# A change to a kernel

A Trainium2 kernel in raw Bass. Each change is traced through the code before it is run; then its result is given, and at the end why.

## The inputs

From the reference program:

~~~python
D_MODEL = 1024
BATCH = 1
SEQ = 256
DEPTH = 2
GRID_W = 64
CTX_LEN = 256
HEAD_DIM = 64
ATT_Q_HEADS = 8
ATT_KV_HEADS = 2
ATT_WINDOW = 128
ATT_BLOCK = 128
RET_HEADS = 4
RET_CHUNK = 128
RET_K_SCALE = HEAD_DIM ** -0.5
CONV_CH = 256
CONV_WIDTH = 31
ROPE_BASE = 10000.0
ROPE_FREQS = HEAD_DIM // 4
D_ATT = ATT_Q_HEADS * HEAD_DIM
D_RET = RET_HEADS * HEAD_DIM
D_MIX = D_ATT + D_RET + CONV_CH
ATT_KV_W = ATT_KV_HEADS * HEAD_DIM
C_ATT_K = 0
C_ATT_V = C_ATT_K + ATT_KV_W
C_RET_K = C_ATT_V + ATT_KV_W
C_RET_V = C_RET_K + D_RET
KV_COLS = C_RET_V + D_RET
C_ATT_Q = KV_COLS
C_RET_Q = C_ATT_Q + D_ATT
C_RET_G = C_RET_Q + D_RET
C_CONV = C_RET_G + D_RET
IN_COLS = C_CONV + 2 * CONV_CH
D_FF = 2816
N_EXPERTS = 8
TOP_K = 2
D_FF_EXPERT = 3584
N_DENSE = (DEPTH + 1) // 2
N_MOE = DEPTH // 2
EPS = 1e-6
NEG_INF = -1e30
kernel_name = 'hybrid_parallel_heads_dit_block'
~~~

The reference program's inputs, by name, type and shape:

~~~text
x: float32 [1, 256, 1024]
c: float32 [1, 1024]
ctx: float32 [1, 256, 1024]
c_ctx: float32 [1024]
ada_w: float32 [2, 1024, 6144]
ada_b: float32 [2, 6144]
norm1_w: float32 [2, 1024]
norm2_w: float32 [2, 1024]
w_in: float32 [2, 1024, 2304]
w_out: float32 [2, 1024, 1024]
q_norm_w: float32 [2, 64]
k_norm_w: float32 [2, 64]
attn_sink: float32 [2, 8]
ret_decay_f: float32 [2, 4]
ret_decay_b: float32 [2, 4]
ret_gn_w: float32 [2, 256]
conv_w: float32 [2, 31, 256]
conv_b: float32 [2, 256]
conv_ln_w: float32 [2, 256]
conv_ln_b: float32 [2, 256]
ffn_w_gate: float32 [1, 1024, 2816]
ffn_w_up: float32 [1, 1024, 2816]
ffn_w_down: float32 [1, 2816, 1024]
router_w: float32 [1, 1024, 8]
moe_w_gate: float32 [1, 8, 1024, 3584]
moe_w_up: float32 [1, 8, 1024, 3584]
moe_w_down: float32 [1, 8, 3584, 1024]
~~~

## The kernel

This version passes the check below. Parts that the changes do not touch are left out, as marked.

~~~python
from contextlib import ExitStack
import concourse.bass as bass
from concourse import mybir
ALU = mybir.AluOpType
ACT = mybir.ActivationFunctionType
AX = mybir.AxisListType
F32 = mybir.dt.float32
F32R = mybir.dt.float32r
I32 = mybir.dt.int32
P = 128
D_MODEL, SEQ, CTX_LEN, DEPTH = 1024, 256, 256, 2
HEAD_DIM, Q_HEADS, KV_HEADS, RET_HEADS = 64, 8, 2, 4
# ... lines 13 to 16 left out
KT = D_MODEL // P
TT = SEQ // P
NT = 2 * TT
C_K, C_V, C_RK, C_RV, C_Q, C_RQ, C_RG, C_CONV, IN_COLS = 0, 128, 256, 512, 768, 1280, 1536, 1792, 2304
# ... lines 21 to 25 left out
FF_TILES = D_FF // P
# ... lines 27 to 31 left out
HALF_FF = FF_TILES // 2
ADA_SLICES = 6 * D_MODEL // SLICE
# ... lines 34 to 62 left out
    tok = (np.arange(TT) * P)[None, :] + part[:, None]
# ... lines 64 to 86 left out
def build(nc, io, place):
    ctx = ExitStack()
    with ctx:
# ... lines 90 to 93 left out
        def phase(*tensors):
            guards = [nc.sbuf_tensor(name, [P, n], dt) for name, n, dt in tensors]
            handles = [g.__enter__() for g in guards]
            for g in reversed(guards):
                g.__exit__(None, None, None)
            return handles
        X = sb("X", [P, NT, D_MODEL])
        nconst = place["mask"][0]
        const = sb("const", [P, nconst])
        ada = sb("ada", [P, 48, 2])
        scl = sb("scl", [P, 2, KT, 2])
# ... lines 105 to 119 left out
        dtok = sb("dtok", [P, 2, TT, RET_HEADS, 2])
# ... lines 121 to 123 left out
        ssq = sb("ssq", [P, NT])
        rstd = sb("rstd", [P, NT])
# ... lines 126 to 149 left out
        ident = table("identity")
# ... lines 151 to 153 left out
        KB = 256
# ... lines 155 to 158 left out
        _, distance_t = phase(("gap_distance", 80 * KB, F32), ("distance", 4 * KB, F32))
        CBW = SEQ + CONV_WIDTH - 1
        (_, AD_t, CB_t, AKT, _, decay_t, SC_t, gb, PT_t, VW_t, hTr_t, proj_t, QK_t, RO_t, ST_t, mask_t) = phase(
            ("gap_ad", 16 * KB, F32), ("AD", 8 * KB, F32), ("CB", 4 * CBW + 4 + 4, F32), ("AKT", 2 * KB, F32),
            ("gap_decay", (64 - 24 - 2) * KB - (4 * CBW + 8), F32), ("decay", 8 * KB, F32), ("SC", 8 * KB, F32), ("gb", 8 * KB, F32),
            ("PT", 4 * KB, F32), ("VW", 4 * KB, F32), ("hTr", 32 * KB, F32R), ("proj", 28 * KB, F32),
            ("QK", 10 * KB, F32), ("RO", 4 * KB, F32), ("ST", 2 * KB, F32), ("mask", 4 * KB, F32))
        _, heads_t, _, hTf_t, _, xn_t = phase(
            ("gap_heads", 96 * KB, F32), ("heads", 16 * KB, F32), ("gap_hTf", 16 * KB, F32), ("hTf", 16 * KB, F32),
            ("gap_xn", 12 * KB, F32), ("xn", 16 * KB, F32))
        _, SG_t, YG_t, _, HFr_t, HF_t = phase(
            ("gap_sg", 88 * KB, F32), ("SG", 4 * KB, F32), ("YG", 4 * KB, F32), ("gap_hfr", 32 * KB, F32),
            ("HFr", 44 * KB, F32R), ("HF", 4 * KB, F32))
        _, XEr_t, HTr_t, SA_t, ACC_t, PA_t, XF_t, HE_t, SCAT_t, _, SGE_t, GBX, YS = phase(
# ... lines 173 to 178 stand in the diff
        row = [t[:, :] for t in row_t]
        ahead, behind = distance_t[:, 0:2 * SEQ], distance_t[:, 2 * SEQ:4 * SEQ]
        AD = AD_t[:, :].rearrange("p (h k) -> p h k", h=RET_HEADS)
        CB = CB_t[:, 0:4 * CBW].rearrange("p (c s n) -> p c s n", c=2, s=2)
        AKT = AKT[:, :]
        dec = decay_t[:, :]
        decay = dec.rearrange("p (h k) -> p h k", h=RET_HEADS)
        SC = SC_t[:, :].rearrange("p (b k) -> p b k", b=4)
        CA = gb[:, 0:1024].rearrange("p (c s n) -> p c s n", c=2, s=2)
# ... lines 188 to 190 left out
        VW = VW_t[:, :].rearrange("p (t h d e) -> p t h d e", t=TT, h=RET_HEADS, d=2)
        hTr = hTr_t[:, :].rearrange("p (two k c) -> p two k c", two=2, k=KT)
        hTr_f = hTr_t[:, :].bitcast(F32).rearrange("p (two k c) -> p two k c", two=2, k=KT)
        proj = proj_t[:, :].rearrange("p (t c) -> p t c", t=NT)
        QK = QK_t[:, :].rearrange("p (t h d) -> p t h d", t=NT, d=HEAD_DIM)
        CP = QK_t[:, 0:4 * SEQ].rearrange("p (b s n) -> p b s n", b=2, s=2)
        RO = RO_t[:, :].rearrange("p (t c) -> p t c", t=NT)
        ST = ST_t[:, :].rearrange("p (c n) -> p c n", c=2)
        mask = mask_t[:, :].rearrange("p (t k) -> p t k", t=TT)
        TMP = AD_t[:, 0:1280]
        AQT = heads_t[:, 0:2048].rearrange("p (r t n) -> p r t n", r=4, t=NT)
        RT = heads_t[:, 2048:4096].rearrange("p (b t n) -> p b t n", b=4, t=NT)
# ... lines 203 to 208 stand in the diff
        HFr = HFr_t[:, :].rearrange("p (two f n) -> p two f n", two=2, f=HALF_FF)
        HFr_f = HFr_t[:, :].bitcast(F32).rearrange("p (two f n) -> p two f n", two=2, f=HALF_FF)
        XEr = XEr_t[:, :].rearrange("p (b two k s) -> p b two k s", b=2, two=2, k=KT)
        XEr_f = XEr_t[:, :].bitcast(F32).rearrange("p (b two k s) -> p b two k s", b=2, two=2, k=KT)
# ... lines 213 to 217 left out
        XF = XF_t[:, :].rearrange("p (k s) -> p k s", k=KT)
        WR = XF_t[:, :].rearrange("p (b i s) -> p b i s", b=2, i=4)
# ... lines 220 to 229 left out
        h_hi, h_lo = sem("h_high_ready"), sem("h_low_ready")
# ... lines 231 to 235 left out
        v_full, v_done = sem("vector_bank_full"), sem("vector_bank_evacuated")
        a_full, a_done = sem("scalar_bank_full"), sem("scalar_bank_evacuated")
# ... lines 238 to 241 left out
        mod1_ready, mod2_ready = sem("first_modulation_ready"), sem("second_modulation_ready")
        sq_ready, rstd_ready, xn_ready = sem("squares_ready"), sem("rstd_ready"), sem("normalized_ready")
        x_ready = sem("residual_ready")
        dneg_ready, dln_ready = sem("decay_arg_ready"), sem("decay_ln_ready")
        dexp_in, dexp_out = sem("decay_exponents_ready"), sem("decay_exp_ready")
# ... lines 247 to 275 left out
            def after(s, n=1):
                seen[s] = seen.get(s, 0) + n
                eng.wait_ge(s, seen[s])
# ... lines 279 to 288 left out
        def cols(w, a, b, k0=0, k1=KT):
            return w[k0 * P:k1 * P, a:b].rearrange("(k p) n -> p k n", p=P)
        IN_SLICES = [(C_Q, C_RQ), (0, 384), (384, 768), (C_RQ, C_CONV), (C_CONV, IN_COLS)]
        HALVES = ((0, KT // 2), (KT // 2, KT))
        items = []
        first = {}
        ff_split = [(0, 4), (4, 8), (8, HALF_FF)]
# ... lines 296 to 315 left out
        for layer in range(DEPTH):
# ... lines 317 to 366 left out
        last_use = {}
        job = {}
        @block.tensor
        def _(pe):
# ... lines 371 to 373 left out
            def open_v(name=None):
                n = n_v[0]
                n_v[0] += 1
                turn_v[0] = (turn_v[0] + 1) % ring_v[0]
                b = VB[turn_v[0]]
                if turn_v[0] in user_v:
                    pe.wait_ge(v_done, user_v[turn_v[0]] + 1)
                user_v[turn_v[0]] = n
                v_bank.append(b)
                if name:
                    job[name] = n
                return b
            def open_a(name=None):
                n = n_a[0]
                n_a[0] += 1
                if n >= len(AB):
                    pe.wait_ge(a_done, n - len(AB) + 1)
                if name:
                    job[name] = n
                return AB[n % len(AB)]
            def next_item():
                n = n_i[0]
                n_i[0] += 1
                _, k, width, _, s = items[n]
                pe.wait_ge(lo_ready, n + 1)
                hi, lo = (parts[:, s, i, 0:k * width].rearrange("p (k n) -> p k n", k=k) for i in range(2))
                return n, hi, lo
            def part_used(n, mm):
                n_u[0] += 1
                mm.then_inc(slot_used, 1)
                last_use[n] = (slot_used, n_u[0])
            def three(out, st, mv, start, stop):
                nc.tensor.matmul(out, st[0], mv[0], start=start, stop=False)
                nc.tensor.matmul(out, st[0], mv[1], start=False, stop=False)
                return nc.tensor.matmul(out, st[1], mv[0], start=False, stop=stop)
            n_h = [0]
            def ada_product():
# ... lines 411 to 414 left out
                _, s, half, r = adas[n]
# ... lines 416 to 423 left out
            def fold_rows(group):
# ... lines 425 to 427 left out
                bias = table("bias_mixed" if group == 1 else "bias_same")[0:2 * ADA_SLICES, c0:c1]
# ... lines 429 to 437 left out
            def turn_normalized(streams, first_chunk=0, last_chunk=KT, credits=False):
                signals = [down_half, down_done] * CREDIT if credits else []
                if first_chunk == 0:
                    after(xn_ready, TT * len(streams))
                for kp, s in [(kp, s) for kp in range(KT // 2) for s in streams][first_chunk:last_chunk]:
                    b = open_v(("normalized", n_norm[0], kp, s)) if s == 0 else open_a(("normalized", n_norm[0], kp, s))
                    for kk in range(2):
                        for t in range(TT):
                            k = 2 * kp + kk
                            mm = nc.tensor.transpose(b[:, (kk * TT + t) * P:(kk * TT + t + 1) * P],
                                                     xn[:, s * TT + t, k * P:(k + 1) * P], ident)
                            if signals and not (kk and t == TT - 1):
                                mm.then_inc(signals.pop(), 1)
# ... lines 451 to 456 stand in the diff
                    outs = [(open_v if t % 2 == 0 else open_a)(("in", layer, a, t)) for t in tiles]
# ... lines 458 to 465 stand in the diff
                                           (hi[:, k - k0, :], lo[:, k - k0, :]), k == 0, k == KT - 1)
                            if k1 == KT:
                                mm.then_inc(v_full if t % 2 == 0 else a_full, 1)
                        if k0 == 0:
                            part_used(n, mm)
                    last_use[n] = (a_full, n_a[0])
                cols_ = (SEQ + CTX_LEN) if layer == 0 else SEQ
                outs = [(ct, half, open_a(("conv_gate", layer, ct)) if half else open_v(("conv_value", layer, ct))) for ct in range(2) for half in (1, 0)]
                for k0, k1 in HALVES:
                    n, hi, lo = next_item()
                    for ct, half, b in outs:
# ... lines 477 to 480 left out
                        if k1 == KT:
                            mm.then_inc(a_full if half else v_full, 1)
# ... lines 483 to 485 left out
            def turn_heads(layer):
# ... lines 487 to 490 left out
                mm.then_inc(v_full, 1)
                pe.wait_ge(a_done, n_a[0])
# ... lines 493 to 627 left out
            def project_out(layer):
                pe.wait_ge(v_done, n_v[0])
                pe.wait_ge(a_done, n_a[0])
                for half in range(2):
                    outs = [open_v() for _ in tiles_of(layer)]
                    for k0, k1 in HALVES:
                        n, hi, lo = next_item()
                        for t in tiles_of(layer):
                            tok = slice(t * P, (t + 1) * P)
# ... lines 637 to 639 left out
                            if k1 == KT:
                                mm.then_inc(v_full, 1)
# ... lines 642 to 645 left out
            def dense_ffn():
                for p0 in range(0, FF_TILES, HALF_FF):
                    for f in range(p0, p0 + HALF_FF):
                        n, hi, lo = next_item()
                        for half in range(2):
                            b = open_a(("gate", f)) if half == 0 else open_v(("up", f))
                            c0 = half * P
                            for k in range(KT):
                                if f == 0 and half == 0 and k % (KT // 2) == 0:
                                    after(h_lo, KT // 2)
                                mm = three(b[:, :], (hi[:, k, c0:c0 + P], lo[:, k, c0:c0 + P]),
                                           (hTr[:, 0, k, :], hTr[:, 1, k, :]), k == 0, k == KT - 1)
                            mm.then_inc(a_full if half == 0 else v_full, 1)
                        last_use[n] = (v_full, n_v[0])
                    if p0 == 0:
                        spread_gate(5, (0, 1))
                        pe.wait_ge(a_done, n_a[0])
# ... lines 663 to 669 stand in the diff
                            for f in range(f0, f1):
                                for t in range(NT):
                                    tok = slice(t * P, (t + 1) * P)
                                    mm = three(outs[t][:, :], (HFr[:, 0, f, tok], HFr[:, 1, f, tok]),
                                               (hi[:, f - f0, :], lo[:, f - f0, :]), f == 0, f == HALF_FF - 1)
                                    if f == HALF_FF - 1:
                                        mm.then_inc(v_full, 1)
                            if f1 < HALF_FF:
# ... lines 678 to 683 stand in the diff
                pe.wait_ge(v_done, n_v[0] - 1)
                for t in range(TT):
                    for k in range(KT):
                        mm = nc.tensor.matmul(b[:, t * N_EXPERTS:(t + 1) * N_EXPERTS], hTf[:, k, t * P:(t + 1) * P],
                                              routw[:, k, :],
                                              start=(k == 0), stop=(k == KT - 1))
                mm.then_inc(v_full, 1)
# ... lines 691 to 693 left out
                nc.tensor.matmul(b[:, 0:8], table("before"), chosen[:, 0, :], start=True, stop=True)
                nc.tensor.matmul(b[:, 8:16], table("ones"), chosen[:, 0, :], start=True, stop=False)
                nc.tensor.matmul(b[:, 8:16], table("before"), chosen[:, 1, :], start=False, stop=True)
                nc.tensor.matmul(b[:, 16:24], table("ones"), chosen[:, 0, :], start=True, stop=False)
                nc.tensor.matmul(b[:, 16:24], table("ones"), chosen[:, 1, :], start=False, stop=True).then_inc(v_full, 1)
            def scatter_matrices(part):
                for e in range(0, N_EXPERTS, 2):
# ... lines 701 to 706 left out
                    mm.then_inc(v_full, 1)
            def experts(part):
                G, U, Y, T, M = bank[0], bank[1], bank[2:4], bank[4:6], bank[6:8]
# ... lines 710 to 729 left out
                def pair(i, opening):
# ... lines 731 to 750 left out
                    def down(g, n):
                        pe.wait_ge(ht_ready, i * PAIR_SLICES + (s0 + g + 1))
                        for half in range(2):
                            hi, lo = (v.rearrange("p (j h) n -> p j h n", h=2) for v in weights(n + half))
# ... lines 755 to 782 left out
                pe.wait_ge(v_done, n_v[0])
                pe.wait_ge(a_done, n_a[0])
# ... lines 785 to 792 left out
            for layer in range(DEPTH):
                streams = (0, 1) if layer == 0 else (0,)
                if layer == 0:
                    after(cond_ready)
                    for _ in range(2 * EARLY - 2):
                        ada_product()
                    turn_normalized((0, 1), 0, KT - 1)
                    for _ in range(2):
                        ada_product()
                    after(bias_in, 16)
# ... lines 803 to 810 stand in the diff
                states()
                retention(layer)
                attention(layer)
                turn_conv(layer)
# ... lines 815 to 831 left out
        def _(sp):
# ... lines 833 to 835 left out
            sp.dma_start(X[:, 0:TT, :], io["x"].rearrange("b (t p) n -> p (b t) n", p=P)).then_inc(x_in, 16)
            sp.dma_start(X[:, TT:NT, :], io["ctx"].rearrange("b (t p) n -> p (b t) n", p=P)).then_inc(x_in, 16)
# ... lines 838 to 840 left out
            for is_ada, n in order_in:
# ... lines 842 to 849 left out
                srcs, k, width, _, _ = items[n]
# ... lines 851 to 885 left out
        def _(act):
# ... lines 887 to 889 left out
            def take():
                n = n_a[0]
                n_a[0] += 1
                act.wait_ge(a_full, n + 1)
                return AB[n % len(AB)]
# ... lines 895 to 897 left out
            def split_to(stop):
                while n_hi[0] < stop:
                    n = n_hi[0]
                    n_hi[0] += 1
                    _, k, width, r, s = items[n]
                    act.wait_ge(raw_loaded[r], 16 * split_loaded[n])
                    if holders[s] is not None:
                        act.wait_ge(*last_use[holders[s]])
                    if n == first["ffn"] + 2:
                        act.wait_ge(v_full, job[("mixed", 0)])
                    holders[s] = n
                    nc.scalar.activation(parts[:, s, 0, 0:k * width], raw[:, r, 0:k * width], ACT.Copy).then_inc(hi_ready, 1)
            def small_loads(layer):
# ... lines 911 to 916 left out
                for dst, src in ((qkw[:, 0, :], "q_norm_w"), (qkw[:, 1, :], "k_norm_w"), (sink[:, :], "attn_sink"),
                                 (dlog[:, 0, :], "ret_decay_f"), (dlog[:, 1, :], "ret_decay_b"),
                                 (gnw[:, :], "ret_gn_w"), (lnw[:, :], "conv_ln_w"), (lnb[:, :], "conv_ln_b")):
                    src = io[src][layer]
                    act.dma_start(dst, src.unsqueeze(0).broadcast_to([P, src.shape[0]])).then_inc(small_in, 16)
# ... lines 922 to 932 stand in the diff
                    for kk in range(2):
                        k = 2 * kp + kk
                        ins = nc.scalar.activation(hTf[:, k, SEQ:2 * SEQ], b[:, kk * SEQ:(kk + 1) * SEQ], ACT.Identity,
                                                   bias=ada[:, 3 * which * KT + k, 1:2], scale=scl[:, which, k, 1:2])
                    ins.then_inc(a_done, 1)
                    for s, done in ((0, v_done), (1, a_done)):
                        act.wait_ge(done, job[("normalized", n_norm[0], kp, s)] + 1)
# ... lines 940 to 945 stand in the diff
                for s in streams:
                    for half in range(2):
                        copy_out(rows[:, s, half * 512:(half + 1) * 512], take()[:, :])
            def attention(layer, base):
                its = [(t, r, g) for t in tiles_of(layer) for r in range(4) for g in range(2)]
                for n in range(len(its) + 2):
                    if n < len(its):
                        t, r, g = its[n]
                        head, turn = g * 4 + r, (n // 8) % 2
                        k0 = 0 if t < TT else SEQ
                        after(negm_ready)
                        nc.scalar.activation(SC[:, n % 4, k0:], SC[:, n % 4, k0:], ACT.Exp, bias=negm[:, turn, head:head + 1],
                                             scale=HEAD_DIM ** -0.5, accum_out=rsum[:, turn, head:head + 1]).then_inc(exp_ready, 1)
                        if n % 8 == 7:
                            after(sarg_ready)
                            nc.scalar.activation(esink[:, turn, :], esink[:, turn, :], ACT.Exp).then_inc(esink_ready, 1)
                    if n >= 2:
                        m = n - 2
                        k0 = 0 if its[m][0] < TT else SEQ
# ... lines 965 to 976 left out
            def experts(part):
                G, T, M = bank[0], bank[4:6], bank[6]
                s0, j0 = part * N_EXPERTS * EF_SLICES, part * GATHERS
                def gathered(i, j):
                    act.wait_ge(gather_full, i * 4 + (2 * (j0 + j) + 1))
                    for k in range(4):
                        ins = nc.scalar.activation(XF[:, k, :], M[:, k * P:(k + 1) * P], ACT.Identity,
                                                   bias=ada[:, 3 * KT + k, 0:1], scale=scl[:, 1, k, 0:1])
# ... lines 985 to 1020 left out
            for layer in range(DEPTH):
                tiles = tiles_of(layer)
                nt = len(tiles)
                if layer == 0:
                    small_loads(0)
                    act.wait_ge(c_in, 32)
                    after(cond_clear)
                    nc.scalar.activation(cond[:, :, COND_PAD:COND_PAD + 2], cload[:, :, :].rearrange("p s k -> p k s"), ACT.Silu)\
# ... lines 1029 to 1035 stand in the diff
                    act.dma_start(distance_t[:, :], io["shape_tables"][:, a:a + 2 * n]).then_inc(distance_in, 16)
                after(dneg_ready)
                step(nc.scalar.activation(dln[:, :, :], dneg[:, :, :], ACT.Exp))
# ... lines 1039 to 1051 stand in the diff
                    split_to(W + 2 * s + 4)
                split_to(W + 10)
                ncol = SEQ * (2 if layer == 0 else 1)
                for ct in range(2):
                    nc.scalar.activation(SC[:, ct, 0:ncol], take()[:, 0:ncol], ACT.Sigmoid).then_inc(a_done, 1)
                act.wait_ge(v_done, job[("in", layer, C_RQ, tiles[-1] - 1)] + 1)
                act.wait_ge(a_done, job[("in", layer, C_RQ, tiles[-1])] + 1)
# ... lines 1059 to 1069 left out
                for t in tiles:
                    for half in range(2):
                        n = job[("mix", layer, t, half)]
                        act.wait_ge(v_full, n + 1)
                        nc.scalar.activation(hTr[:, 0, 4 * half:4 * half + 4, t * P:(t + 1) * P],
                                             v_bank[n][:, :].rearrange("p (k n) -> p k n", k=4), ACT.Copy).then_inc(mix_hi, 1)
# ... lines 1076 to 1080 left out
                if layer == 0:
# ... lines 1082 to 1084 left out
                    def hidden_high(f):
                        act.wait_ge(v_done, job[("up", f)] + 1)
                        nc.scalar.activation(HFr[:, 0, f % HALF_FF, :], HF[:, f % 2, :], ACT.Copy).then_inc(ff_hi, 1)
                    for p0 in range(0, FF_TILES, HALF_FF):
                        for f in range(p0, p0 + HALF_FF):
                            b = take()
                            if f >= 2:
                                act.wait_ge(v_done, job[("up", f - 2)] + 1)
                            nc.scalar.activation(SG[:, f % 2, :], b[:, :], ACT.Silu).then_inc(a_done, 1)
                            if f > p0:
                                hidden_high(f - 1)
                            n += 1
                            split_to(n)
                        hidden_high(p0 + HALF_FF - 1)
# ... lines 1099 to 1105 stand in the diff
            nc.scalar.activation(best[:, 3, :], best[:, 2, :], ACT.Exp).then_inc(lexp_out, 1)
            gate_rows(GBX[:, :].rearrange("p (s n) -> p s n", s=1), (0,))
            experts(0)
            after(most_ready)
            over = act.value_load(mosti[0:1, 0:1], min_val=0, max_val=SEQ)
# ... lines 1111 to 1115 left out
        def _(pool):
# ... lines 1117 to 1121 left out
            def root_squares(nt):
                for t in range(nt):
                    after(sq_ready)
                    rsqrt(rstd[:, t:t + 1], lnt[:, t:t + 1], ssq[:, t:t + 1], 1.0 / D_MODEL).then_inc(rstd_ready, 1)
            step(nc.gpsimd.memset(nhalf[:, :], -0.5))
            for layer in range(DEPTH):
                nt = len(tiles_of(layer))
# ... lines 1129 to 1134 stand in the diff
                    after(qss_ready)
                    rsqrt(qrs[:, t, lo:], qst[:, t, lo:], qss[:, t, lo:], 1.0 / HEAD_DIM).then_inc(qrs_ready, 1)
                after(dexp_out, 2)
                pool.wait_ge(v_done, job[("in", layer, 384, 2)] + 1)
                pool.wait_ge(a_done, job[("in", layer, 384, 3)] + 1)
                for t in range(TT):
                    val = proj[:, TT + t, C_RV:C_RV + 256].rearrange("p (h e) -> p h e", h=RET_HEADS)
                    for d in range(2):
                        ins = nc.gpsimd.tensor_tensor(VW[:, t, :, d, :], val,
                                                      dtok[:, 0, t, :, d].unsqueeze(2).broadcast_to([P, RET_HEADS, HEAD_DIM]),
                                                      ALU.mult)
                    ins.then_inc(vw_ready, 1)
                pool.wait_ge(v_done, job[("conv_value", layer, 1)] + 1)
                pool.wait_ge(v_done, job[("taps", layer)] + 1)
                ns = nt // TT
                pool.wait_ge(att_read, 1 + layer * (NT + 1))
                for k in range(CONV_WIDTH):
                    src, acc = CB[:, 1, 0:ns, k:k + SEQ], CA[:, 1, 0:ns, :]
# ... lines 1153 to 1162 left out
                    nc.gpsimd.tensor_tensor(acc, acc, prod, ALU.add).then_inc(pool_tap, 1)
# ... lines 1164 to 1170 left out
        def _(dve):
            after = counter(dve)
            step = stepper(dve, v_step)
            n_v = [0]
            x_count = [0]
            n_lo = [0]
            def split_to(stop):
                while n_lo[0] < stop:
                    n = n_lo[0]
                    n_lo[0] += 1
                    _, k, width, r, s = items[n]
                    dve.wait_ge(hi_ready, n + 1)
                    nc.vector.tensor_tensor(parts[:, s, 1, 0:k * width], raw[:, r, 0:k * width], parts_f[:, s, 0, 0:k * width],
                                            ALU.subtract).then_inc(lo_ready, 1)
            def take():
                n = n_v[0]
                n_v[0] += 1
                dve.wait_ge(v_full, n + 1)
                return v_bank[n]
            def emptied():
                dve.wait_ge(v_done, n_v[0])
            def tt(out, a, b, op):
                return nc.vector.tensor_tensor(out, a, b, op)
            def copy_out(out, src):
                nc.vector.tensor_copy(out, src).then_inc(v_done, 1)
# ... lines 1196 to 1206 left out
                after(vectors_full)
                step(nc.vector.tensor_copy(vcols[:, :], OB[:, 96:96 + 2 * KT + 2]))
            def scale_columns(which, ready, n):
                c = (1 + 3 * which) * KT
                nc.vector.scalar_tensor_tensor(scl[:, which, :, :], ada[:, c:c + KT, :], 1.0,
# ... lines 1212 to 1221 stand in the diff
                        after(h_hi)
                        k, c = slice(2 * kp, 2 * kp + 2), slice(s * SEQ, (s + 1) * SEQ)
                        tt(hTr[:, 1, k, c], hTf[:, k, c], hTr_f[:, 0, k, c], ALU.subtract).then_inc(h_lo, 1)
                for kp in range(KT // 2):
                    b = take()
                    for kk in range(2):
                        k = 2 * kp + kk
                        ins = nc.vector.tensor_scalar(hTf[:, k, 0:SEQ], b[:, kk * SEQ:(kk + 1) * SEQ], scl[:, which, k, 0:1],
                                                      ada[:, 3 * which * KT + k, 0:1], ALU.mult, ALU.add)
                    ins.then_inc(v_done, 1)
                    if streams and kp:
# ... lines 1233 to 1238 stand in the diff
                step(tt(dneg[:, :, :], dmin[:, :, :], dln[:, :, :], ALU.subtract))
                for h in range(RET_HEADS):
                    ins = nc.vector.tensor_scalar(decay[:, h, :], ahead, dneg[:, h, 0:1], None, ALU.mult)
                step(ins)
                for h in range(RET_HEADS):
                    nc.vector.scalar_tensor_tensor(decay[:, h, :], behind, dneg[:, h, 1:2], decay[:, h, :], ALU.mult, ALU.add)
                for h in range(RET_HEADS):
                    ins = tt(dtok[:, :, :, h, :].rearrange("p w t d -> p (w t) d"), expo,
                             dneg[:, h, :].unsqueeze(1).broadcast_to([P, 4, 2]), ALU.mult)
                ins.then_inc(dexp_in, 1)
            def head_squares(layer, t):
                if t % 2:
                    dve.wait_ge(a_done, job[("in", layer, 0, t)] + 1)
                lo = 8
                sq = AD_t[:, 1280 * (t % 2):1280 * (t % 2) + 640]
                if t in tiles_of(layer):
                    lo = 0
# ... lines 1256 to 1259 left out
                nc.vector.tensor_reduce(qss[:, t, lo:], sq[:, 64 * lo:640].rearrange("p (h d) -> p h d", d=HEAD_DIM),
                                        AX.X, ALU.add).then_inc(qss_ready, 1)
            def head_norm(layer, t):
# ... lines 1263 to 1272 left out
                if t < TT:
# ... lines 1274 to 1278 left out
                    for half in range(2):
                        ins = tt(b_[:, :, :, 16 * half:16 * half + 16], q4[:, :, :, 16 - 16 * half:32 - 16 * half],
# ... lines 1281 to 1284 left out
                dve.wait_ge(qk_ready, NT * layer + t + 1)
            def projections(layer):
                W = first["in", layer]
                for n, (a, b_) in enumerate(IN_SLICES[:-1]):
                    split_to(W + 2 * n + 3)
# ... lines 1290 to 1296 stand in the diff
                        for t in range(t0, t0 + TT):
                            head_squares(layer, t)
                        head_norm(layer, t0)
                        split_to(W + 2 * n + 5)
# ... lines 1301 to 1304 left out
                for ct in range(2):
                    b = take()
                    dve.wait_ge(a_done, job[("conv_gate", layer, ct)] + 1)
                    tt(CB[:, ct, 0:ns, CONV_WIDTH // 2:CONV_WIDTH // 2 + SEQ], b[:, 0:ns * SEQ].rearrange("p (s n) -> p s n", s=ns),
                       SC[:, ct, 0:ns * SEQ].rearrange("p (s n) -> p s n", s=ns), ALU.mult).then_inc(v_done, 1)
            def retention(layer, base):
                tiles = tiles_of(layer)
# ... lines 1312 to 1336 left out
                for d in range(2):
                    for t in range(TT):
                        out = RO[:, t, :].rearrange("p (h n) -> p h n", h=RET_HEADS)
                        ins = tt(out, out, cross[:, t, d:8:2, :], ALU.add)
# ... lines 1341 to 1433 left out
            def add_gated(half, t, last):
                s = t // TT
                y = YG[:, t % 2, :]
                x = X[:, t, half * 512:(half + 1) * 512]
                tt(y, take()[:, :], GB[:, s, half * 512:(half + 1) * 512], ALU.mult).then_inc(v_done, 1)
                emptied()
                ins = tt(x, x, y, ALU.add)
                if last:
                    ins.then_inc(x_ready, 1)
                    x_count[0] += 1
# ... lines 1444 to 1500 left out
            def experts(part):
                U, Y, T, M = bank[1], bank[2:4], bank[4:6], bank[6:8]
# ... lines 1503 to 1573 left out
            for layer in range(DEPTH):
                tiles = tiles_of(layer)
                layer_negm = 0 if layer == 0 else 8 * NT
                if layer == 0:
                    after(small_in, 16 * N_SMALL)
                nc.vector.tensor_scalar(nsink[:, :], sink[:, :], -1.0, None, ALU.mult)
                logit = dlog[:, :, :].rearrange("p d h -> p h d")
# ... lines 1581 to 1595 stand in the diff
                att_base += NT + 8 * len(tiles)
                conv_norm(layer)
                for t in tiles:
                    for half in range(2):
                        k = slice(4 * half, 4 * half + 4)
                        tok = slice(t * P, (t + 1) * P)
                        b = take()
                        after(mix_hi)
                        tt(hTr[:, 1, k, tok], b[:, :].rearrange("p (k n) -> p k n", k=4), hTr_f[:, 0, k, tok], ALU.subtract)\
                            .then_inc(v_done, 1)
# ... lines 1606 to 1614 left out
                dve.wait_ge(x_ready, x_count[0])
                scale_tokens(tiles)
                modulate(1, (0, 1) if layer == 0 else ())
                if layer == 0:
                    n = first["ffn"] + 3
                    def hidden_low(f):
                        after(ff_hi)
                        tt(HFr[:, 1, f % HALF_FF, :], HF[:, f % 2, :], HFr_f[:, 0, f % HALF_FF, :], ALU.subtract).then_inc(ff_lo, 1)
                    for p0 in range(0, FF_TILES, HALF_FF):
                        for f in range(p0, p0 + HALF_FF):
                            b = take()
                            dve.wait_ge(a_done, job[("gate", f)] + 1)
                            if f >= 2:
                                dve.wait_ge(ff_lo, f - 1)
                            tt(HF[:, f % 2, :], b[:, :], SG[:, f % 2, :], ALU.mult).then_inc(v_done, 1)
                            if f > p0:
                                hidden_low(f - 1)
                            n += 1
                            split_to(n)
                        hidden_low(p0 + HALF_FF - 1)
                        if p0:
# ... lines 1636 to 1648 stand in the diff
            route()
            place_tokens(0)
            nc.vector.memset(ACC_t[:, :], 0.0).then_inc(scatter_read, 1)
            experts(0)
            dve.wait_ge(most_ready, 1)
# ... lines 1654 to 1659 left out
            for t in range(TT):
                step(tt(ACC[:, t, :], ACC[:, t, :], GBX[:, :], ALU.mult))
                tt(X[:, t, :], X[:, t, :], ACC[:, t, :], ALU.add).then_inc(out_ready, 1)
# ... lines 1663 to 1665 left out
def kernel(**inputs):
# ... lines 1667 to 1673 left out
    for name in _INS + ['shape_tables']:
        a = tables if name == 'shape_tables' else _np.ascontiguousarray(inputs[name])
        arrays[f"in_{name}_dram"] = a
        io[name] = nc.dram_tensor(f"in_{name}_dram", a.shape, _mybir.dt.from_np(a.dtype), kind="ExternalInput").ap()
    io["out"] = nc.dram_tensor("out_0_dram", (1, SEQ, D_MODEL), _mybir.dt.float32, kind="ExternalOutput").ap()
# ... lines 1679 to 1681 left out
~~~

## The check

Each version is built for the chip and then run in the instruction-level simulator with its race detector on. The run must end, and the outputs must be finite and agree with the reference within bounds. A version can fail by a data race, a semaphore race, a deadlock, NaN or inf, wrong values, a read of memory that it has not written, or a refusal by the build. The simulator fills memory that was never written with NaN and refuses most reads of bytes that still belong to an earlier tile.

## Change 1, to the kernel above

~~~diff
--- before.py
+++ after.py
@@ -173,6 +173,9 @@
             ("gap_e", 96 * KB, F32), ("XEr", 16 * KB, F32R), ("HTr", 8 * KB, F32R), ("SA", 8 * KB, F32),
             ("ACC", 8 * KB, F32), ("PA", 9 * KB, F32), ("XF", 4 * KB, F32), ("HE", 4 * KB, F32),
             ("SCAT", 2 * KB, F32), ("gap_e2", 9 * KB, F32), ("SGE", 4 * KB, F32), ("GBX", 4 * KB, F32), ("YS", 4 * KB, F32))
+        _, xnx_t = phase(("gap_xnx", 24 * KB, F32), ("xnx", 8 * KB, F32))
+        _, hx0_t, _, hx1_t = phase(("gap_hx0", 88 * KB, F32), ("hx0", 4 * KB, F32), ("gap_hx1", 80 * KB, F32), ("hx1", 4 * KB, F32))
+        _, hxc_t = phase(("gap_hxc", 72 * KB, F32), ("hxc", 8 * KB, F32))
         raw = raw_t[:, :].rearrange("p (s n) -> p s n", s=RAW)
         parts = parts_t[:, :].rearrange("p (s two n) -> p s two n", s=PARTS, two=2)
         parts_f = parts_t[:, :].bitcast(F32).rearrange("p (s two n) -> p s two n", s=PARTS, two=2)
@@ -203,6 +206,9 @@
         CV = AD_t[:, 0:1024].rearrange("p (t c) -> p t c", t=NT)
         hTf = hTf_t[:, :].rearrange("p (k c) -> p k c", k=KT)
         xn = xn_t[:, :].rearrange("p (t c) -> p t c", t=NT)
+        xnx = xnx_t[:, :].rearrange("p (t c) -> p t c", t=TT)
+        hx = [t[:, :].rearrange("p (k c) -> p k c", k=KT // 2) for t in (hx0_t, hx1_t)]
+        hxc = hxc_t[:, :].rearrange("p (k c) -> p k c", k=KT)
         SG = SG_t[:, :].rearrange("p (b n) -> p b n", b=2)
         YG = YG_t[:, :].rearrange("p (b n) -> p b n", b=2)
         HF = HF_t[:, :].rearrange("p (b n) -> p b n", b=2)
@@ -451,6 +457,17 @@
                     mm.then_inc(v_full if s == 0 else a_full, 1)
                 if last_chunk >= len(streams) * KT // 2:
                     n_norm[0] += 1
+            def turn_stream(s):
+                after(xn_ready, TT)
+                for kp in range(KT // 2):
+                    name = ("stream", s, kp)
+                    b = open_v(name) if s else open_a(name)
+                    for kk in range(2):
+                        for t in range(TT):
+                            k = 2 * kp + kk
+                            src = xn[:, TT + t, k * P:(k + 1) * P] if s else xnx[:, t, k * P:(k + 1) * P]
+                            mm = nc.tensor.transpose(b[:, (kk * TT + t) * P:(kk * TT + t + 1) * P], src, ident)
+                    mm.then_inc(v_full if s else a_full, 1)
             def project_in(layer):
                 for a, b_ in IN_SLICES[:-1]:
                     tiles = range(NT) if layer == 0 or b_ <= C_Q else range(TT)
@@ -458,8 +475,12 @@
                     for k0, k1 in HALVES:
                         n, hi, lo = next_item()
                         if a == C_Q:
-                            after(h_lo, KT // 2)
+                            after(h_lo, KT // 4 if layer else KT // 2)
                         for t in tiles:
+                            if layer and t == TT and a == 0 and k0 == 0:
+                                after(h_lo, KT // 2)
+                            if layer and t == 1 and a == C_Q and k0:
+                                turn_stream(1)
                             tok = slice(t * P, (t + 1) * P)
                             for k in range(k0, k1):
                                 mm = three(outs[t][:, 0:b_ - a], (hTr[:, 0, k, tok], hTr[:, 1, k, tok]),
@@ -663,7 +684,7 @@
                     after(ff_lo, HALF_FF)
                     if p0:
                         turn_vectors()
-                    for half in range(2):
+                    for half in range(2 if p0 == 0 else 1):
                         outs = [open_v() for _ in range(NT)]
                         for f0, f1 in ff_split:
                             n, hi, lo = next_item()
@@ -678,6 +699,25 @@
                                 part_used(n, mm)
                             else:
                                 last_use[n] = (v_full, n_v[0])
+                held = []
+                for s in range(2):
+                    outs = [open_v() for _ in range(TT)]
+                    for j, (f0, f1) in enumerate(ff_split):
+                        if s == 0:
+                            held.append(next_item())
+                        n, hi, lo = held[j]
+                        if s and f1 == HALF_FF:
+                            turn_stream(0)
+                        for f in range(f0, f1):
+                            for t in range(TT):
+                                tok = slice((s * TT + t) * P, (s * TT + t + 1) * P)
+                                mm = three(outs[t][:, :], (HFr[:, 0, f, tok], HFr[:, 1, f, tok]),
+                                           (hi[:, f - f0, :], lo[:, f - f0, :]), f == 0, f == HALF_FF - 1)
+                                if f == HALF_FF - 1:
+                                    mm.then_inc(v_full, 1)
+                        if s and f1 < HALF_FF:
+                            part_used(n, mm)
+                    last_use[n] = (v_full, n_v[0])
             def routing():
                 b = open_v()
                 after(router_in, 16)
@@ -803,8 +843,6 @@
                     fold_rows(0)
                     turn_vectors()
                     turn_normalized((0, 1), KT - 1, KT)
-                else:
-                    turn_normalized((0, 1))
                 project_in(layer)
                 turn_heads(layer)
                 turn_qk(layer)
@@ -922,11 +960,12 @@
             def mask_load():
                 a, n = place["mask"]
                 act.dma_start(mask_t[:, :], io["shape_tables"][:, a:a + n]).then_inc(mask_in, 16)
-            def squares(tiles, x_in_tiles=True):
+            def squares(tiles, x_in_tiles=True, early=False):
                 for t in tiles:
                     if x_in_tiles:
                         after(x_ready)
-                    nc.scalar.activation(xn[:, t, :], X[:, t, :], ACT.Square, accum_out=ssq[:, t:t + 1]).then_inc(sq_ready, 1)
+                    junk = xnx[:, t, :] if early else xn[:, t, :]
+                    nc.scalar.activation(junk, X[:, t, :], ACT.Square, accum_out=ssq[:, t:t + 1]).then_inc(sq_ready, 1)
             def modulate(which):
                 for kp in range(KT // 2):
                     b = take()
@@ -940,6 +979,22 @@
                         k, c = slice(2 * kp, 2 * kp + 2), slice(s * SEQ, (s + 1) * SEQ)
                         nc.scalar.activation(hTr[:, 0, k, c], hTf[:, k, c], ACT.Copy).then_inc(h_hi, 1)
                 n_norm[0] += 1
+            def modulate_first():
+                for kp in range(KT // 2):
+                    b = take()
+                    for kk in range(2):
+                        k = 2 * kp + kk
+                        ins = nc.scalar.activation(hx[k // 4][:, k % 4, :], b[:, kk * SEQ:(kk + 1) * SEQ], ACT.Identity,
+                                                   bias=ada[:, k, 0:1], scale=scl[:, 0, k, 0:1])
+                    ins.then_inc(a_done, 1)
+                    act.wait_ge(a_done, job[("stream", 0, kp)] + 1)
+                    k = slice(2 * kp, 2 * kp + 2)
+                    nc.scalar.activation(hTr[:, 0, k, 0:SEQ], hx[kp // 2][:, 2 * (kp % 2):2 * (kp % 2) + 2, :], ACT.Copy).then_inc(h_hi, 1)
+            def context_high():
+                for kp in range(KT // 2):
+                    act.wait_ge(v_done, job[("stream", 1, kp)] + 1)
+                    k = slice(2 * kp, 2 * kp + 2)
+                    nc.scalar.activation(hTr[:, 0, k, SEQ:], hxc[:, k, :], ACT.Copy).then_inc(h_hi, 1)
             def copy_out(out, src):
                 nc.scalar.activation(out, src, ACT.Copy).then_inc(a_done, 1)
             def gate_rows(rows, streams):
@@ -1029,7 +1084,7 @@
                         .then_inc(cond_ready, 1)
                     mask_load()
                     act.wait_ge(x_in, 32)
-                squares(range(NT), x_in_tiles=layer > 0)
+                squares(range(TT if layer else 0, NT), x_in_tiles=layer > 0)
                 if layer:
                     mask_load()
                     a, n = place["ahead"]
@@ -1039,13 +1094,21 @@
                 nc.scalar.activation(dln[:, :, :], dln[:, :, :], ACT.Ln, bias=1.0).then_inc(dln_ready, 1)
                 W = first["in", layer]
                 split_to(W + 2)
-                after(mod1_ready)
-                modulate(0)
-                after(dexp_in)
-                nc.scalar.activation(decay, decay, ACT.Exp).then_inc(dexp_out, 1)
-                nc.scalar.activation(dtok[:, :, :, :, :], dtok[:, :, :, :, :], ACT.Exp).then_inc(dexp_out, 1)
+                if layer == 0:
+                    after(mod1_ready)
+                    modulate(0)
+                def decay_factors():
+                    after(dexp_in)
+                    nc.scalar.activation(decay, decay, ACT.Exp).then_inc(dexp_out, 1)
+                    nc.scalar.activation(dtok[:, :, :, :, :], dtok[:, :, :, :, :], ACT.Exp).then_inc(dexp_out, 1)
+                if layer == 0:
+                    decay_factors()
                 for s, (a, b_) in enumerate(IN_SLICES[:-1]):
                     split_to(W + 2 * s + 3)
+                    if layer and s == 0:
+                        context_high()
+                    if layer and s == 1:
+                        decay_factors()
                     for t in (range(NT) if layer == 0 or b_ <= C_Q else range(TT)):
                         if t % 2:
                             copy_out(proj[:, t, a:b_], take()[:, 0:b_ - a])
@@ -1099,7 +1162,12 @@
                         if p0 == 0:
                             gate_rows(GB, (0, 1))
                         n += 2 * len(ff_split)
-                        split_to(min(n, first["in", 1] + 2))
+                        split_to(min(n, first["in", 1]))
+                    squares(range(TT), early=True)
+                    split_to(first["in", 1] + 1)
+                    after(mod1_ready)
+                    modulate_first()
+                    split_to(first["in", 1] + 2)
             for n in range(PARTS):
                 split_expert(0, n, 0)
             after(lexp_in)
@@ -1129,6 +1197,8 @@
                 root_squares(NT)
                 pool.wait_ge(mod1_ready, layer + 1)
                 pool.wait_ge(lo_ready, first["in", layer])
+                if layer:
+                    pool.wait_ge(a_done, job[("stream", 0, KT // 2 - 1)] + 1)
                 nc.gpsimd.memset(CB, 0.0).then_inc(pad_ready, 1)
                 for t in range(NT):
                     lo = 0 if t in tiles_of(layer) else 8
@@ -1212,10 +1282,11 @@
                                                vcols[:, which * KT:(which + 1) * KT].unsqueeze(2).broadcast_to([P, KT, 2]),
                                                ALU.add, ALU.mult).then_inc(ready, 1)
                 dve.wait_ge(ready, n)
-            def scale_tokens(tiles):
+            def scale_tokens(tiles, early=False):
                 for t in tiles:
                     after(rstd_ready)
-                    nc.vector.tensor_scalar(xn[:, t, :], X[:, t, :], rstd[:, t:t + 1], None, ALU.mult).then_inc(xn_ready, 1)
+                    out = xnx[:, t, :] if early else xn[:, t, :]
+                    nc.vector.tensor_scalar(out, X[:, t, :], rstd[:, t:t + 1], None, ALU.mult).then_inc(xn_ready, 1)
             def modulate(which, streams):
                 def low(kp):
                     for s in streams:
@@ -1233,6 +1304,27 @@
                         low(kp - 1)
                 if streams:
                     low(KT // 2 - 1)
+            def first_low():
+                for kp in range(KT // 2):
+                    after(h_hi)
+                    k = slice(2 * kp, 2 * kp + 2)
+                    tt(hTr[:, 1, k, 0:SEQ], hx[kp // 2][:, 2 * (kp % 2):2 * (kp % 2) + 2, :], hTr_f[:, 0, k, 0:SEQ], ALU.subtract)\
+                        .then_inc(h_lo, 1)
+            def modulate_context():
+                def low(kp):
+                    after(h_hi)
+                    k = slice(2 * kp, 2 * kp + 2)
+                    tt(hTr[:, 1, k, SEQ:], hxc[:, k, :], hTr_f[:, 0, k, SEQ:], ALU.subtract).then_inc(h_lo, 1)
+                for kp in range(KT // 2):
+                    b = take()
+                    for kk in range(2):
+                        k = 2 * kp + kk
+                        ins = nc.vector.tensor_scalar(hxc[:, k, :], b[:, kk * SEQ:(kk + 1) * SEQ], scl[:, 0, k, 1:2],
+                                                      ada[:, k, 1:2], ALU.mult, ALU.add)
+                    ins.then_inc(v_done, 1)
+                    if kp:
+                        low(kp - 1)
+                low(KT // 2 - 1)
             def decay_arguments():
                 after(dln_ready)
                 after(distance_in, 16)
@@ -1290,7 +1382,11 @@
                     for t in (range(NT) if layer == 0 or b_ <= C_Q else range(TT)):
                         if t % 2 == 0:
                             copy_out(proj[:, t, a:b_], take()[:, 0:b_ - a])
+                    if layer and n == 0:
+                        modulate_context()
                     split_to(W + 2 * n + 4)
+                    if layer and n == 0:
+                        decay_arguments()
                     if n in (1, 2):
                         emptied()
                         t0 = (n - 1) * TT
@@ -1581,15 +1677,16 @@
                 nc.vector.tensor_scalar(dmin[:, :, :], logit, 0.0, None, ALU.min)
                 nc.vector.scalar_tensor_tensor(dneg[:, :, :], logit, -1.0, logit, ALU.mult, ALU.min)\
                     .then_inc(dneg_ready, 1)
-                scale_tokens(range(NT))
+                scale_tokens(range(TT if layer else 0, NT))
                 if layer == 0:
                     ada_rows(0)
                     vectors()
                     ada_columns(0)
                     scale_columns(0, mod1_ready, 1)
                 split_to(first["in", layer] + 2)
-                modulate(0, (0, 1))
-                decay_arguments()
+                if layer == 0:
+                    modulate(0, (0, 1))
+                    decay_arguments()
                 projections(layer)
                 retention(layer, att_base + NT)
                 attention(layer, att_base + NT)
@@ -1636,13 +1733,21 @@
                             after(small_in, 16 * N_SMALL)
                             vectors()
                             scale_columns(0, mod1_ready, 2)
-                        for half in range(2):
+                        for half in range(2 if p0 == 0 else 1):
                             for j in range(len(ff_split)):
                                 if j == len(ff_split) - 1:
                                     for t in tiles:
-                                        add_gated(half, t, p0 > 0 and half == 1)
+                                        add_gated(half, t, False)
                                 n += 1
-                                split_to(min(n, first["in", 1] + 2))
+                                split_to(min(n, first["in", 1]))
+                    for t in range(TT):
+                        add_gated(1, t, True)
+                    dve.wait_ge(x_ready, x_count[0])
+                    scale_tokens(range(TT), early=True)
+                    split_to(first["in", 1] + 1)
+                    first_low()
+                    for t in range(TT, NT):
+                        add_gated(1, t, True)
                     dve.wait_ge(x_ready, x_count[0])
             for n in range(PARTS):
                 split_expert(0, n, 0)
~~~

### Trace

**Step 1. Hunks in order.**
- Phases: xnx is at 24–32 KB, hx0 at 88–92, hx1 at 172–176 and hxc at 72–80. Views: xnx is 2×1024, each hx is 4×256, hxc is 8×256.
- PE `turn_stream(s)`: four transposed groups. s=0 reads xnx into A banks; s=1 reads xn tiles 2,3 into V banks.
- PE `project_in`: layer 1 splits its h_lo waits and calls `turn_stream(1)` in the C_Q slice.
- PE `dense_ffn`: the last half goes by stream, with three weight items held; `turn_stream(0)` comes before the last chunk. Layer 1's `turn_normalized` goes.
- ACT: early squares, `modulate_first`, `context_high`, `decay_factors` moved.
- Pool: one more wait before the CB memset.
- DVE: early `scale_tokens`, `first_low`, `modulate_context`, decay arguments moved, last adds split.

**Step 2. What shares the new bytes?** The printed phases place CB from 24 KB and AKT after it, decay 64–72, SC 72–80, gb 80–88, PT/SG 88–92, VW/YG 92–96, hTr 96–128, proj 128–156, xn 156–172, HFr 128–172, mask/HF 172–176. So xnx lies on CB, AKT and a gap; hx0 on SG/PT; hx1 on HF/mask/YS; hxc on SC. Lines 155–158 and 188–190 are left out, so any further alias there cannot be judged.

**Step 3. Are SG and HF finished when hx is written?** PE passes `after(ff_lo, HALF_FF)` before the down products, so every `hidden_low` has read HF, and the SG products preceded those on DVE. ACT reaches hx only through `take()` on a bank filled by `turn_stream(0)`, later on PE. The chain closes both buffers.

**Step 4. Can the mask DMA overwrite hx1 too early?** In layer 1 ACT runs `squares(range(TT...))`, then `mask_load()`. The squares need x_ready for tiles 2 and 3. DVE raises those in `add_gated(1, t, True)`, written after `first_low()`. `first_low` has waited h_hi for kp=3, hence also for ACT's copy out of hx1. The DMA is issued after both readers. The distance DMA into 80–84 likewise follows the last use of GB.

**Step 5. Does the held-weight loop keep its slots?** In `dense_ffn`, call the held items A, B, C. s=0 takes all three; s=1 issues `part_used` for A and B and leaves `last_use[C] = (v_full, n_v[0])` after the loop. Between s=1's opens and that line only A banks are opened, so n_v counts tile 3's job, and its increment is the last matmul on C. The s=0 value is overwritten while PE is traced, before the other engines read `last_use`.
PARTS is left out. DVE's existing lookahead (initial `first["ffn"] + 3`, one more after each f) keeps f+1, f+2, f+3 split once f is done, which suits three slots. With three, the next input item I0 needs A free. `part_used` for A precedes `turn_stream(0)`, so ACT's `split_to(first["in", 1] + 1)` before `modulate_first` cannot block PE.

**Step 6. Is there a cycle at the end of layer 0?** DVE adds tiles 0,1 (v_full from s=0), raising x_ready twice. ACT squares into xnx, Pool gives rstd 0 and 1, and DVE scales into xnx, raising xn_ready twice. PE transposes, ACT modulates and raises h_hi four times, DVE `first_low` raises h_lo four times, then adds tiles 2,3. Behind `turn_stream(0)`, PE's last chunk depends on ACT through the early squares that xn_ready needs and through the A banks that ACT empties. Pool stays in `root_squares(NT)` at t=2 until ACT's later squares; nothing in between needs Pool. No cycle appears. mod1_ready 2 is raised before these halves.

**Step 7. Could tile 2's square overwrite HFr while tile 3's matmul reads it?** ACT may write xn tile 2 (164–168 KB) once tile 2 is added, while PE runs f=10 for t=3. The low half of HFr begins at 150 KB, 2 KB per f: 164–168 holds f=7 and 8, while f=10 lies at 170–172 and its high half at 148–150. The t=3 reads of f=7,8 precede tile 2's increment, and the Trainium skill's tensor-engine page says matmuls complete in program order. Xn tile 3 (168–172) waits for tile 3's own add, after the final matmul. The overlap is harmless.

**Step 8. Layer 1's first slice, with counts.** C_Q has tiles 0,1: t0 on V, t1 on A. PE waits h_lo 2 per half, 4 in all, and kp order makes the first two cover k=0..3. At k0=4, t0 raises v_full first; then `turn_stream(1)` opens four V banks, then t1 finishes. DVE takes t0, then four stream banks: the same order. ACT does `context_high` first, each kp waiting v_done of that kp's job, then takes t1. DVE's `low(kp-1)` waits only for h_hi of a kp already released. A small V ring would make a stream bank wait for t0's evacuation, which DVE does first. Slice (0,384) waits four more h_lo at t=2, total 8. The open accumulation in t1's A bank is not touched by V transposes.

**Step 9. Are later reuses ordered?** Pool's CB memset waits `job[("stream", 0, KT // 2 - 1)] + 1` on a_done, so all xnx transposes are complete. SC's next printed write, the conv gate, comes through a_full after PE waited h_lo, so hxc's DVE reads are done; ACT's reads precede those via h_hi. QK tile 3 (163.5–166 KB) overlaps xn tile 2 but is written in slice n=2, after DVE consumed the stream banks. proj needs t0's v_full, after HFr is dead.

**Step 10. Does moving the decay work leave a stuck wait?** DVE runs `decay_arguments` after `split_to(W + 4)`; ACT's item W+3 split comes at the end of s=0, after t1. ACT then splits W+4 and waits dexp_in. With three slots W+4 replaces W+1, released by t1's a_full. DVE needs only dln and the distance, both prior on ACT. dexp_out still rises by 2 per layer, as Pool expects. Distance (80–84) is read before CA is written, since taps wait for later DVE jobs.

**Step 11. Names and operands.** `n_norm` now skips layer 1's first pass on PE and on ACT alike, so the second pass is number 2 on PE. Any use of that number in left-out lines cannot be seen. Stream 0 takes column 0 of ada and scl and context takes column 1, as the streams require. The x_ready count per tile is unchanged. New outputs are ordinary SBUF writes from PSUM or SBUF, all at partition 0.

**Step 12. Weighing.** No printed line yields a fault. The riskiest access is hx1 under the mask DMA, closed by the x_ready waits in `squares(range(TT if layer else 0, NT), ...)`, since those adds follow `first_low()`. Residual doubt lies in the unseen PARTS, ring sizes and aliases. The forecast is a pass.

Verdict before the run: it passes the check (chance of passing: 82 in 100).

### Result

The version passed the check. It also gave the right result on a Trainium2 chip.

## Why change 1 passed

A near version failed with a data race:

~~~text
RaceCondition: Single-core race (core 0)
WRITE(hTf) without proper synchronization with prior op WRITE(proj) which is DVE instruction #473, but this WRITE is only synchronized with DVE instructions through #471.
Prior Instruction I-15395 : DVE TensorCopy wait:S[vector_bank_full]>=125 out=[dt.float32@proj_set+768:[[7168, 128], [1, 512]]] in=[dt.float32@bank3_set:[[512, 128], [1, 512]]]  update:S[vector_bank_evacuated]++1
[cut]
~~~

From that version to this one:

~~~diff
--- before.py
+++ after.py
@@ -176,4 +176,5 @@
         _, xnx_t = phase(("gap_xnx", 24 * KB, F32), ("xnx", 8 * KB, F32))
         _, hx0_t, _, hx1_t = phase(("gap_hx0", 88 * KB, F32), ("hx0", 4 * KB, F32), ("gap_hx1", 80 * KB, F32), ("hx1", 4 * KB, F32))
+        _, hxc_t = phase(("gap_hxc", 72 * KB, F32), ("hxc", 8 * KB, F32))
         raw = raw_t[:, :].rearrange("p (s n) -> p s n", s=RAW)
         parts = parts_t[:, :].rearrange("p (s two n) -> p s two n", s=PARTS, two=2)
@@ -208,4 +209,5 @@
         xnx = xnx_t[:, :].rearrange("p (t c) -> p t c", t=TT)
         hx = [t[:, :].rearrange("p (k c) -> p k c", k=KT // 2) for t in (hx0_t, hx1_t)]
+        hxc = hxc_t[:, :].rearrange("p (k c) -> p k c", k=KT)
         SG = SG_t[:, :].rearrange("p (b n) -> p b n", b=2)
         YG = YG_t[:, :].rearrange("p (b n) -> p b n", b=2)
@@ -993,5 +995,5 @@
                     act.wait_ge(v_done, job[("stream", 1, kp)] + 1)
                     k = slice(2 * kp, 2 * kp + 2)
-                    nc.scalar.activation(hTr[:, 0, k, SEQ:], hTf[:, k, SEQ:], ACT.Copy).then_inc(h_hi, 1)
+                    nc.scalar.activation(hTr[:, 0, k, SEQ:], hxc[:, k, :], ACT.Copy).then_inc(h_hi, 1)
             def copy_out(out, src):
                 nc.scalar.activation(out, src, ACT.Copy).then_inc(a_done, 1)
@@ -1313,10 +1315,10 @@
                     after(h_hi)
                     k = slice(2 * kp, 2 * kp + 2)
-                    tt(hTr[:, 1, k, SEQ:], hTf[:, k, SEQ:], hTr_f[:, 0, k, SEQ:], ALU.subtract).then_inc(h_lo, 1)
+                    tt(hTr[:, 1, k, SEQ:], hxc[:, k, :], hTr_f[:, 0, k, SEQ:], ALU.subtract).then_inc(h_lo, 1)
                 for kp in range(KT // 2):
                     b = take()
                     for kk in range(2):
                         k = 2 * kp + kk
-                        ins = nc.vector.tensor_scalar(hTf[:, k, SEQ:2 * SEQ], b[:, kk * SEQ:(kk + 1) * SEQ], scl[:, 0, k, 1:2],
+                        ins = nc.vector.tensor_scalar(hxc[:, k, :], b[:, kk * SEQ:(kk + 1) * SEQ], scl[:, 0, k, 1:2],
                                                       ada[:, k, 1:2], ALU.mult, ALU.add)
                     ins.then_inc(v_done, 1)
~~~

The near version broke at the storage for layer 1's context values. `modulate_context` runs right after DVE has copied tile 0's C_Q columns into `proj`. The near version wrote those values to `hTf[:, k, SEQ:2 * SEQ]`.

By the printed phases `proj` is at 128–156 KB and `hTf` at 128–144 KB. The message's prior write, `proj_set+768` with 512 elements, is tile 0's C_Q copy at 131–133 KB. `hTf[:, 1, SEQ:2 * SEQ]` is at 131–132 KB. The later writer is the `tensor_scalar` in `modulate_context`: among the lines that differ it is the only one that writes `hTf`, and the version without that write passed. The message gives the rule: that write was synchronized only through DVE #471, while the copy is #473. A wait alone would still leave live query columns overwritten (not run).

This version uses `hxc_t` at 72–80 KB, the bytes of SC, clear of `proj`. The next printed SC write is the conv gate's Sigmoid, behind `take()`. Before that bank fills, PE has waited for four h_lo increments in C_Q and for four more at `t == TT`. By then `low` has read every `hxc` pair, each after ACT's copy raised h_hi. The simulator passed this version, and the separate chip run gave the right result.

The trace in hindsight. Step 9 decided it in part: it closed the reuse of `hxc` through h_lo. Step 2 placed `hxc` on SC and `proj` at 128–156 KB, but left out `hTf` at 128–144 KB, so the trace did not see why the context values need their own buffer. Step 12 ranked hx1 under the mask DMA as the riskiest access; the near run points to the context store instead.

Step 11 is false in "New outputs are ordinary SBUF writes": the transposes in `turn_stream` write PSUM banks.

Steps 5 and 10 assumed three slots, and step 8 a V ring whose size is left out. The result settles those doubts, and the unseen aliases, only as far as this version runs correctly.

To carry over. When a modulation is moved behind the start of a projection, compute the byte range of its scratch buffer against every buffer already being filled by then, and check that the buffer's next writer waits for the last scratch read.
